# SBUF placement of the FFN-phase buffers: base offsets, seven-product weight parts, normalised activations and gate temporaries

A Trainium2 kernel in raw Bass, reviewed for correctness before it was run.

## The reference

~~~python
import numpy as np
import jax, jax.numpy as jnp
from jax import lax
D_MODEL = 1024
BATCH = 1
SEQ = 512
DEPTH = 1
HEAD_DIM = 64
NSA_HEADS = 8
NSA_KV_GROUPS = 2
NSA_HPG = NSA_HEADS // NSA_KV_GROUPS
CMP_BLOCK = 32
CMP_STRIDE = 16
CMP_HIDDEN = 256
SEL_BLOCK = 64
SEL_TOPK = 16
NSA_WINDOW = 512
Q_BLOCK = 128
FORCE_SCORE = 1e6
DIL_GROUPS = ((128, 1), (512, 4), (2048, 16))
DIL_HPG = 4
DIL_HEADS = DIL_HPG * len(DIL_GROUPS)
DIL_BLOCK = 128
D_FF = -(-8 * D_MODEL // (3 * 256)) * 256
NSA_Q = NSA_HEADS * HEAD_DIM
NSA_KV = 3 * 2 * NSA_KV_GROUPS * HEAD_DIM
NSA_GATE = NSA_HEADS * 3
DIL_QKV = 3 * DIL_HEADS * HEAD_DIM
MERGE_GATE = 2 * D_MODEL
IN_SPLITS = tuple(int(c) for c in np.cumsum([NSA_Q, NSA_KV, NSA_GATE, DIL_QKV]))
D_IN = NSA_Q + NSA_KV + NSA_GATE + DIL_QKV + MERGE_GATE
NSA_OUT = NSA_HEADS * HEAD_DIM
DIL_OUT = DIL_HPG * HEAD_DIM
N_ALIBI = NSA_HEADS + DIL_HEADS
EPS = 1e-6
NEG_INF = -1e30
TINY = 1e-30
kernel_name = "hybrid_nsa_dilated_alibi_trunk"
def rmsnorm(x, g):
    xf = x.astype(jnp.float32)
    y = xf * lax.rsqrt(jnp.mean(xf * xf, axis=-1, keepdims=True) + EPS)
    return (y * g.astype(jnp.float32)).astype(x.dtype)
def alibi_slopes():
    k = jnp.arange(1, N_ALIBI + 1, dtype=jnp.float32)
    s = jnp.exp2(-8.0 * k / N_ALIBI)
    d0 = s[:DIL_HPG]
    d1 = s[DIL_HPG:2 * DIL_HPG]
    nsa = s[2 * DIL_HPG:2 * DIL_HPG + NSA_HEADS]
    d2 = s[2 * DIL_HPG + NSA_HEADS:]
    return nsa, (d0, d1, d2)
def masked_softmax(s, mask):
    s = jnp.where(mask, s, NEG_INF)
    m = jnp.max(s, axis=-1, keepdims=True)
    e = jnp.where(mask, jnp.exp(s - m), 0.0)
    l = jnp.sum(e, axis=-1, keepdims=True)
    lt = jnp.maximum(l, TINY)
    return e / lt, (m + jnp.log(lt))[..., 0]
def compress(kv, pe, w1, w2):
    B, S, G, hd = kv.shape
    n_c = (S - CMP_BLOCK) // CMP_STRIDE + 1
    idx = jnp.arange(n_c)[:, None] * CMP_STRIDE + jnp.arange(CMP_BLOCK)[None, :]
    blk = kv[:, idx] + pe[:, None, :]
    blk = blk.transpose(0, 1, 3, 2, 4).reshape(B, n_c, G, CMP_BLOCK * hd)
    return jax.nn.silu(blk @ w1) @ w2
def nsa_attention(q, kvs, gates, pe_k, pe_v, w_ck1, w_ck2, w_cv1, w_cv2, slopes):
    B, S, H, hd = q.shape
    G, Hg = NSA_KV_GROUPS, NSA_HPG
    k_cmp, v_cmp = kvs[:, :, 0, 0], kvs[:, :, 0, 1]
    k_slc, v_slc = kvs[:, :, 1, 0], kvs[:, :, 1, 1]
    k_win, v_win = kvs[:, :, 2, 0], kvs[:, :, 2, 1]
    kc = compress(k_cmp, pe_k, w_ck1, w_ck2)
    vc = compress(v_cmp, pe_v, w_cv1, w_cv2)
    n_c = kc.shape[1]
    n_s = S // SEL_BLOCK
    n_top = min(SEL_TOPK, n_s)
    c_start = jnp.arange(n_c) * CMP_STRIDE
    pos_c = (c_start + CMP_BLOCK - 1).astype(jnp.float32)
    s_start = jnp.arange(n_s) * SEL_BLOCK
    overlap = jnp.clip(jnp.minimum(c_start[:, None] + CMP_BLOCK, s_start[None, :] + SEL_BLOCK)
                       - jnp.maximum(c_start[:, None], s_start[None, :]), 0).astype(jnp.float32) / CMP_BLOCK
    kb = k_slc.reshape(B, n_s, SEL_BLOCK, G, hd).transpose(0, 3, 1, 2, 4)
    vb = v_slc.reshape(B, n_s, SEL_BLOCK, G, hd).transpose(0, 3, 1, 2, 4)
    pad_w = ((0, 0), (NSA_WINDOW, 0), (0, 0), (0, 0))
    kw = jnp.pad(k_win, pad_w)
    vw = jnp.pad(v_win, pad_w)
    qs = (q * (hd ** -0.5)).reshape(B, S, G, Hg, hd)
    gs = gates.reshape(B, S, G, Hg, 3)
    m = slopes.reshape(G, Hg)[:, :, None, None]
    bi = jnp.arange(B)[:, None, None, None]
    gi = jnp.arange(G)[None, :, None, None]
    j = jnp.arange(n_s)
    def block(i):
        s0 = i * Q_BLOCK
        qb = lax.dynamic_slice_in_dim(qs, s0, Q_BLOCK, axis=1)
        gb = lax.dynamic_slice_in_dim(gs, s0, Q_BLOCK, axis=1)
        t = s0 + jnp.arange(Q_BLOCK)
        tf = t.astype(jnp.float32)
        sc = jnp.einsum('bqghd,bngd->bghqn', qb, kc).astype(jnp.float32)
        dc = tf[:, None] - pos_c[None, :]
        pc, _ = masked_softmax(sc - m * dc, dc >= 0)
        o_c = jnp.einsum('bghqn,bngd->bqghd', pc, vc)
        imp = jnp.einsum('bghqn,nj->bgqj', pc, overlap)
        jt = t // SEL_BLOCK
        valid = j[None, :] <= jt[:, None]
        forced = (j[None, :] == 0) | (j[None, :] == jt[:, None]) | (j[None, :] == jt[:, None] - 1)
        score = jnp.where(forced, FORCE_SCORE, jnp.where(valid, imp, -1.0))
        top, idx = lax.top_k(score, n_top)
        ks = kb[bi, gi, idx]
        vs = vb[bi, gi, idx]
        pos_s = idx[..., None] * SEL_BLOCK + jnp.arange(SEL_BLOCK)
        ds = (t[:, None, None] - pos_s).astype(jnp.float32)
        mask_s = ((top >= 0)[..., None] & (ds >= 0)).reshape(B, G, 1, Q_BLOCK, n_top * SEL_BLOCK)
        ss = jnp.einsum('bqghd,bgqnld->bghqnl', qb, ks).astype(jnp.float32)
        ss = ss.reshape(B, G, Hg, Q_BLOCK, n_top * SEL_BLOCK)
        ps, _ = masked_softmax(ss - m[None] * ds.reshape(B, G, 1, Q_BLOCK, n_top * SEL_BLOCK), mask_s)
        o_s = jnp.einsum('bghqk,bgqkd->bqghd', ps, vs.reshape(B, G, Q_BLOCK, n_top * SEL_BLOCK, hd))
        kwb = lax.dynamic_slice_in_dim(kw, s0, Q_BLOCK + NSA_WINDOW, axis=1)
        vwb = lax.dynamic_slice_in_dim(vw, s0, Q_BLOCK + NSA_WINDOW, axis=1)
        pos_w = s0 - NSA_WINDOW + jnp.arange(Q_BLOCK + NSA_WINDOW)
        dw = t[:, None] - pos_w[None, :]
        mask_w = (dw >= 0) & (dw < NSA_WINDOW) & (pos_w[None, :] >= 0)
        sw = jnp.einsum('bqghd,bkgd->bghqk', qb, kwb).astype(jnp.float32)
        pw, _ = masked_softmax(sw - m * dw.astype(jnp.float32), mask_w)
        o_w = jnp.einsum('bghqk,bkgd->bqghd', pw, vwb)
        o = gb[..., 0:1] * o_c + gb[..., 1:2] * o_s + gb[..., 2:3] * o_w
        return o.reshape(B, Q_BLOCK, H * hd)
    out = lax.map(block, jnp.arange(S // Q_BLOCK))
    return out.transpose(1, 0, 2, 3).reshape(B, S, H * hd)
def dilated_group(q, k, v, window, dil, slopes):
    B, S, Hg, hd = q.shape
    L = S // dil
    steps = window // dil
    c = DIL_BLOCK
    nb = -(-L // c)
    Lp = nb * c
    def sub(a):
        a = a.reshape(B, L, dil, Hg, hd).transpose(0, 2, 3, 1, 4)
        return jnp.pad(a, ((0, 0), (0, 0), (0, 0), (0, Lp - L), (0, 0)))
    def band(a):
        ap = jnp.pad(sub(a), ((0, 0), (0, 0), (0, 0), (c, 0), (0, 0)))
        prev = ap[:, :, :, :Lp].reshape(B, dil, Hg, nb, c, hd)
        cur = ap[:, :, :, c:].reshape(B, dil, Hg, nb, c, hd)
        return jnp.concatenate([prev, cur], axis=4)
    qs = (sub(q) * (hd ** -0.5)).reshape(B, dil, Hg, nb, c, hd)
    kband, vband = band(k), band(v)
    s = jnp.einsum('brhnqd,brhnkd->brhnqk', qs, kband).astype(jnp.float32)
    qi = jnp.arange(c)
    ki = jnp.arange(2 * c)
    delta = qi[:, None] + c - ki[None, :]
    k_abs = jnp.arange(nb)[:, None] * c - c + ki[None, :]
    mask = (delta >= 0)[None] & (delta <= steps)[None] & (k_abs[:, None, :] >= 0)
    bias = slopes[:, None, None, None] * (delta * dil).astype(jnp.float32)[None, None]
    p, lse = masked_softmax(s - bias, mask)
    o = jnp.einsum('brhnqk,brhnkd->brhnqd', p, vband).reshape(B, dil, Hg, Lp, hd)[:, :, :, :L]
    o = o.transpose(0, 3, 1, 2, 4).reshape(B, S, Hg, hd)
    lse = lse.reshape(B, dil, Hg, Lp)[..., :L].transpose(0, 3, 1, 2).reshape(B, S, Hg)
    return o, lse
def setup_inputs(seed: int = 0) -> dict:
    key = jax.random.key(seed)
    ks = jax.random.split(key, 16)
    def nrm(k, shape, fan):
        return jax.random.normal(k, shape, jnp.float32) * (fan ** -0.5)
    def gain(k, shape):
        return 1.0 + 0.01 * jax.random.normal(k, shape, jnp.float32)
    return {
        "x": jax.random.normal(ks[0], (BATCH, SEQ, D_MODEL), jnp.float32),
        "norm_mix": gain(ks[1], (DEPTH, D_MODEL)),
        "w_in": nrm(ks[2], (DEPTH, D_MODEL, D_IN), D_MODEL),
        "pe_k": 0.1 * jax.random.normal(ks[3], (DEPTH, CMP_BLOCK, HEAD_DIM), jnp.float32),
        "pe_v": 0.1 * jax.random.normal(ks[4], (DEPTH, CMP_BLOCK, HEAD_DIM), jnp.float32),
        "w_ck1": nrm(ks[5], (DEPTH, CMP_BLOCK * HEAD_DIM, CMP_HIDDEN), CMP_BLOCK * HEAD_DIM),
        "w_ck2": nrm(ks[6], (DEPTH, CMP_HIDDEN, HEAD_DIM), CMP_HIDDEN),
        "w_cv1": nrm(ks[7], (DEPTH, CMP_BLOCK * HEAD_DIM, CMP_HIDDEN), CMP_BLOCK * HEAD_DIM),
        "w_cv2": nrm(ks[8], (DEPTH, CMP_HIDDEN, HEAD_DIM), CMP_HIDDEN),
        "w_up_nsa": nrm(ks[9], (DEPTH, NSA_OUT, D_MODEL), NSA_OUT),
        "w_up_dil": nrm(ks[10], (DEPTH, DIL_OUT, D_MODEL), DIL_OUT),
        "w_out": nrm(ks[11], (DEPTH, D_MODEL, D_MODEL), D_MODEL),
        "norm_ffn": gain(ks[12], (DEPTH, D_MODEL)),
        "w_ffn_in": nrm(ks[13], (DEPTH, D_MODEL, 2 * D_FF), D_MODEL),
        "w_ffn_out": nrm(ks[14], (DEPTH, D_FF, D_MODEL), D_FF),
        "norm_final": gain(ks[15], (D_MODEL,)),
    }
def reference(x, norm_mix, w_in, pe_k, pe_v, w_ck1, w_ck2, w_cv1, w_cv2, w_up_nsa, w_up_dil,
              w_out, norm_ffn, w_ffn_in, w_ffn_out, norm_final):
    B, S, D = x.shape
    slopes_nsa, slopes_dil = alibi_slopes()
    for l in range(DEPTH):
        h = rmsnorm(x, norm_mix[l])
        proj = h @ w_in[l]
        q_a, kv_a, g_a, qkv_b, g_m = jnp.split(proj, IN_SPLITS, axis=-1)
        q_a = q_a.reshape(B, S, NSA_HEADS, HEAD_DIM)
        kv_a = kv_a.reshape(B, S, 3, 2, NSA_KV_GROUPS, HEAD_DIM)
        g_a = jax.nn.sigmoid(g_a).reshape(B, S, NSA_HEADS, 3)
        y_a = nsa_attention(q_a, kv_a, g_a, pe_k[l], pe_v[l], w_ck1[l], w_ck2[l],
                            w_cv1[l], w_cv2[l], slopes_nsa)
        qkv_b = qkv_b.reshape(B, S, 3, len(DIL_GROUPS), DIL_HPG, HEAD_DIM)
        outs, lses = [], []
        for gidx, (window, dil) in enumerate(DIL_GROUPS):
            o_g, lse_g = dilated_group(qkv_b[:, :, 0, gidx], qkv_b[:, :, 1, gidx],
                                       qkv_b[:, :, 2, gidx], window, dil, slopes_dil[gidx])
            outs.append(o_g)
            lses.append(lse_g)
        wts = jax.nn.softmax(jnp.stack(lses, axis=-1), axis=-1)
        y_b = jnp.sum(jnp.stack(outs, axis=-1) * wts[..., None, :], axis=-1).reshape(B, S, DIL_OUT)
        gate_a, gate_b = jnp.split(jax.nn.sigmoid(g_m), 2, axis=-1)
        merged = gate_a * (y_a @ w_up_nsa[l]) + gate_b * (y_b @ w_up_dil[l])
        x = x + (merged @ w_out[l]).astype(x.dtype)
        h = rmsnorm(x, norm_ffn[l])
        gt, up = jnp.split(h @ w_ffn_in[l], 2, axis=-1)
        x = x + ((jax.nn.silu(gt) * up) @ w_ffn_out[l]).astype(x.dtype)
    return rmsnorm(x, norm_final)
_drawn_inputs = setup_inputs
def setup_inputs(seed=0):
    import zlib
    import numpy as np
    out = dict(_drawn_inputs(seed))
    spreads = {}
    factors = {'norm_mix': 8.0, 'pe_k': 8.0, 'pe_v': 10.514, 'norm_ffn': 33.077, 'norm_final': 32.717}
    for name, (base, spread) in spreads.items():
        noise = np.random.default_rng([zlib.crc32(name.encode()), seed]).standard_normal(out[name].shape)
        drawn = base * np.exp(spread * noise) if base else spread * noise
        out[name] = __import__('jax').numpy.asarray(drawn.astype(out[name].dtype))
    for name, factor in factors.items():
        out[name] = (out[name] * factor).astype(out[name].dtype)
    return out
~~~

## The kernel before

This version passed the check below.

Parts that the change does not touch are left out, as marked.

~~~python
from contextlib import ExitStack
import concourse.bass as bass
from concourse import mybir
F32 = mybir.dt.float32
F32R = mybir.dt.float32r
I32 = mybir.dt.int32
ALU = mybir.AluOpType
ACT = mybir.ActivationFunctionType
AX = mybir.AxisListType
P = 128
D = 1024
S = 512
KC = D // P
TT = S // P
HD = 64
NH = 8
NG = 3
DIL = (1, 4, 16)
FF = 2816
FT = FF // P
SEVEN = tuple(range(5, 22))
T_AT = (1, 2, 3, 0)
CMP = 32
PP = 16
CH = 256
EPS = 1e-6
NEG = -1e30
TINY = 1e-30
QSCALE = HD ** -0.5
SLOPE = [2.0 ** (-8.0 * k / 20) for k in range(1, 21)]
SLOPE_DIL = [SLOPE[0:4], SLOPE[4:8], SLOPE[16:20]]
SLOPE_NSA = SLOPE[8:16]
C_Q, C_KC, C_KS, C_VS, C_KW, C_VW = 0, 512, 768, 896, 1024, 1152
C_QB, C_GM = 1304, 3608
VA_N = 280
U_CMP, U_QB, U_KB, U_VB, U_QA, U_KA, U_VA, U_GM, U_UP, U_WO, U_IN, U_OUT = 0, 1, 4, 7, 10, 12, 13, 14, 22, 26, 30, 52
N_UNITS = U_OUT + FT // 2
SLOT = KC * VA_N
TILES = [(u, a) for u in range(U_UP) for a in range(4 if u in (7, 8, 9, 13) else 2)]
FIRST_TILE = {u: TILES.index((u, 0)) for u in range(U_UP)}
LAST_TILE = {u: max(n for n, t in enumerate(TILES) if t[0] == u) for u in range(U_UP)}
NSA_STEPS = [((0, 3),), ((0, 0), (0, 2)), ((0, 1), (1, 1)), ((1, 3),), ((1, 0), (1, 2))]
NSA_N = 4 * len(NSA_STEPS)
B_OFF = [0, 128, 384, 640]
DIL_STEPS = [(0, (1, 2)), (0, (3, 0)), (1, (0, 1, 2, 3)), (2, (0, 1, 2, 3))]
BESIDE_DIL_SCORES = (3, 3, 3, 4)
BESIDE_MERGE = 2
BESIDE_DIL_OUT = (0, 1, 1, 1)
BESIDE_CMP = (3, 1, 0, 0, 2, 0, 0, 0, 1)
HALVES_NSA = (4, 2)
def sevens(u):
    return sum(v < u for v in SEVEN)
def plains(u):
    return u - sevens(u)
def schedule():
    jobs = [("tile", n) for n in range(FIRST_TILE[U_QB + 2] + 1)]
    jobs.append(("cmp_hidden", 0))
    jobs += [("tile", n) for n in range(FIRST_TILE[U_QB + 2] + 1, FIRST_TILE[U_KB])]
    jobs.append(("cmp_spin", 0))
    jobs += [("tile", n) for n in range(FIRST_TILE[U_KB], FIRST_TILE[U_KB + 1])]
    jobs.append(("cmp_kv", 0))
    jobs += [("tile", n) for n in range(FIRST_TILE[U_KB + 1], FIRST_TILE[U_VB])]
    tile = iter(range(FIRST_TILE[U_VB], len(TILES)))
    def beside(count):
        jobs.extend(("tile", next(tile)) for _ in range(count))
    for m in range(4):
        jobs.append(("dil_scores", m))
        beside(BESIDE_DIL_SCORES[m])
    jobs.append(("dil_merge", 0))
    beside(BESIDE_MERGE)
    for m in range(4):
        jobs.append(("dil_turn", m))
        beside(BESIDE_DIL_OUT[m])
        jobs += [("dil_scores", 4 + m), ("dil_out", m)]
    beside(BESIDE_CMP[0])
    jobs.append(("dil_merge", 1))
    beside(BESIDE_CMP[1])
    jobs.append(("cmp_scores", 0))
    beside(BESIDE_CMP[2])
    jobs.append(("dil_turn", 4))
    beside(BESIDE_CMP[3])
    jobs.append(("cmp_scale", 0))
    beside(BESIDE_CMP[4])
    jobs += [("dil_turn", 5), ("dil_out", 4)]
    beside(BESIDE_CMP[5])
    jobs.append(("cmp_turn", 0))
    jobs += [("dil_turn", 6), ("dil_out", 5)]
    beside(BESIDE_CMP[6])
    jobs += [("dil_turn", 7), ("dil_out", 6)]
    beside(BESIDE_CMP[7])
    jobs.append(("dil_out", 7))
    halves = []
    def parts(count):
        for _ in range(count):
            n, k = halves.pop(0)
            jobs.append(("part", (n, k)))
            if k:
                jobs.append(("evac", n))
                if TILES[n][1] == 0:
                    jobs.append(("next_unit", TILES[n][0] + 1))
    jobs += [("parts_of_k", 0), ("parts_of_q", 0)]
    beside(BESIDE_CMP[8])
    halves = [(n, 4 * h) for n in tile for h in range(2)]
    jobs += [("scores", 0), ("scores", 1), ("reduce", 0), ("exps", 0), ("reduce", 1), ("exps", 1), ("scale", 0), ("scale", 1),
             ("parts_of_q", 1)]
    parts(HALVES_NSA[0])
    for n in range(2, NSA_N + 2, 2):
        more = n < NSA_N
        if more:
            jobs += [("scores", n), ("scores", n + 1)]
        jobs.append(("turn", n - 2))
        if more:
            jobs += [("reduce", n), ("exps", n)]
        parts(1)
        if more:
            jobs.append(("scale", n))
        if n % 5 == 1:
            jobs.append(("out", n - 2))
        jobs.append(("turn", n - 1))
        if more:
            jobs += [("reduce", n + 1), ("exps", n + 1)]
        parts(1)
        if more:
            jobs.append(("scale", n + 1))
            if n in (6, 10):
                jobs.append(("parts_of_q", (n + 2) // 4))
        if n % 5 != 1:
            jobs.append(("out", n - 2))
        jobs.append(("out", n - 1))
    parts(HALVES_NSA[1])
    assert not halves
    return jobs
SCHEDULE = schedule()
WARM_UP = 7
TILE_BANK = {}
for _at, (_job, _n) in enumerate(SCHEDULE):
    if _job == "tile":
        TILE_BANK[_n] = 4 + _n if _n < 2 else 6 + _n % 2
    elif _job == "part":
        TILE_BANK[_n[0]] = 7
_nsa = [_n[0] for _job, _n in SCHEDULE if _job == "part"]
TILE_BANK[_nsa[0]], TILE_BANK[_nsa[-1]] = 6, 3
def by_act(n):
    return U_VB <= TILES[n][0] < U_QA or TILES[n][0] == U_VA
def evac_count(n):
    return sum(by_act(v) == by_act(n) for v in range(LAST_TILE[U_CMP] + 1, n + 1))
def unit_parts(u):
    if u == U_CMP:
        return 0, KC * 256
    if u == U_VA:
        return 2, KC * VA_N
    if U_QA <= u < U_KA:
        return 4, KC * 256
    if U_UP <= u < U_WO:
        return 3, 6 * 256
    return 2, KC * 256
def raw_count(u):
    return 16 * sum(unit_parts(v)[0] for v in range(u % 2, u + 1, 2))
def trunk(nc, x, norm_mix, w_in, pe_k, pe_v, w_ck1, w_ck2, w_cv1, w_cv2, w_up_nsa, w_up_dil,
          w_out, norm_ffn, w_ffn_in, w_ffn_out, norm_final, out, scratch):
    with ExitStack() as ctx:
        def sem(name):
            return ctx.enter_context(nc.semaphore(name))
        def at(name, shape, offset, dt=F32):
            return nc.alloc_sbuf_tensor_at(name, [P, *shape], dt, offset=offset)
        A = BASE
        E = A + 32768
        Fo = E + 26624
        B = Fo + 10240
        C = B + 6 * 4 * SLOT
        Dd = C + 16384
        G = Dd + 36864
        H = G + 4 * 4400
        nhi, nlo = (at(f"n_{k}", [KC, S], A + o, F32R) for k, o in (("hi", 0), ("lo", 16384)))
        raw = [at(f"w_raw{i}", [SLOT], B + 4 * SLOT * i) for i in range(2)]
        whi = [at(f"w_hi{i}", [SLOT], B + 4 * SLOT * (2 + i), F32R) for i in range(2)]
        wlo = [at(f"w_lo{i}", [SLOT], B + 4 * SLOT * (4 + i), F32R) for i in range(2)]
        qa = at("qa", [4, S], C)
        ka = at("ka", [2, S], C + 8192)
        va = at("va", [TT, 256], C + 12288)
        vnat = [at(f"v_nat{g}", [TT, 256], C + 4096 * (g + 1)) for g in (1, 2)]
        qb = at("qb", [6, S], Dd)
        kb = at("kb", [6, S], Dd + 12288)
        vb = at("vb", [NG, TT, 256], Dd + 24576)
        gm = at("gm", [16, S], Dd)
        wck = [at("wck_k", [PP, CH], C), at("wck_v", [PP, CH], Dd + 12288)]
        xs = at("xs", [TT, D], E)
        xsq = at("xsq", [2, D], E + 16384)
        xsq_dve = at("xsq_dve", [4, 512], Fo)
        blk = [at(f"blk_{k}", [PP, 2, CMP], E + 4096 * i) for i, k in enumerate("kv")]
        dp = at("dil_p", [2, 1920], E)
        dbias = at("dil_bias", [4, 512], E + 15360)
        khl = at("k_parts", [2, 2, S], E + 8192, F32R)
        qhl = [at("q_parts0", [2, S], Dd + 32768, F32R), at("q_parts1", [2, S], E + 20480, F32R)]
        nbias = [at("nsa_bias0", [2, S], H + 14464), at("nsa_bias1", [2, S], E + 16384)]
        npt = at("nsa_probs_t", [2, 2, 512], Fo)
        sp = [at(f"probs{i}", [2, 512], E + 4096 * i) for i in range(2)]
        cbias = at("cmp_bias", [TT, NH, CMP], H + 4096)
        yhi, ylo = (at(f"y_{k}", [6, S], E + o, F32R) for k, o in (("hi", 0), ("lo", 12288)))
        pt = at("probs_t", [2, 2, 512], Fo)
        ident = at("ident", [P], G)
        dist = at("dist", [S], G + 512, I32)
        cmask = at("cmask", [S], G + 2560)
        mask0 = at("mask0", [256], G + 4608)
        mask2 = at("mask2", [P], G + 5632)
        distc = at("distc", [TT, CMP], G + 6144, I32)
        maskc = at("maskc", [TT, CMP], G + 6656)
        pct = [at(f"pc_t{g}", [S], G + 7168 + 2048 * g) for g in range(2)]
        hs = at("hs", [2, 2, 2 * CMP], G + 11264)
        hrows = at("h_rows", [CH], H + 5120)
        kc = at("kc", [2 * CMP], G + 12288)
        vc = at("vc", [2, HD], G + 4608)
        vcst = at("vc_stack", [4, 2, HD], G + 5120)
        w2k = at("w2k", [2, 2, HD], G + 13056)
        w2v = at("w2v", [2, HD], G + 14080)
        crows = at("crows", [P], G + 14592)
        cst = at("cst", [2, 32], G + 15104)
        cvec = at("cvec", [48], G + 15360)
        gate = at("gate", [TT, NH * 3], G + 15552)
        st = at("st", [4, 8], G + 15936)
        ust = at("ust", [2, 4, TT], G + 16064)
        dm = at("dm", [NG, TT, 4], G + 16192)
        tok = at("tok", [TT, 2, 4], G + 16416)
        dmx = at("dmx", [3, TT, 2], G + 16544)
        de = at("de", [NG, TT, 2], G + 16640)
        dz = at("dz", [NG, TT, 2], G + 16736)
        dw = at("dw", [NG, TT, 2], G + 16832)
        dwl = at("dwl", [2, TT, 2], G + 16928)
        rrow = at("rrow", [S], H + 12288)
        ones = at("ones", [P], G + 17024)
        rhalf = at("rhalf", [2, TT], H + 14368)
        ctmp = at("cmp_tmp", [2, S], Fo)
        ya = at("ya", [4, S], H)
        yb = at("yb", [2, S], H + 8192)
        sc = at("cmp_p", [TT, NH, CMP], H)
        th = at("tanh_h", [CH], H + 4096)
        mhi, mlo = nhi, nlo
        x2 = at("x2", [TT, D], C)
        hhi, hlo = (at(f"h_{k}", [KC, S], Dd + o, F32R) for k, o in (("hi", 0), ("lo", 16384)))
        mt = at("merge_tmp", [2, 3, S], Fo - 2048)
        actt = at("act_t", [FT, S], A)
        ahi, alo = (at(f"a_{k}", [2, 2, S], A + 45056 + o, F32R) for k, o in (("hi", 0), ("lo", 8192)))
        tg = at("tanh_g", [2, S], A + 61440)
        tm = at("gate_mul", [2, S], A + 65536)
        gfin = at("gfin", [D], G + 512)
        ss_end = at("ss_end", [2], G + 16416)
        sq = at("square", [D], H)
        gs = at("gate_scaled", [2, S], H + 4096)
        xg = at("xg", [TT, D], Dd)
        ahi7 = [[at(f"wa_hi{j}", [KC, P], o, F32R), at(f"wa22_hi{j}", [4, P], o2, F32R)]
                for j, o, o2 in ((0, Dd + 32768, G + 4608), (1, H, G + 8704))]
        alo7 = [[at(f"wa_lo{j}", [KC, P], o, F32R), at(f"wa22_lo{j}", [4, P], o2, F32R)]
                for j, o, o2 in ((0, H + 8192, G + 6656), (1, H + 14464, G + 10752))]
        shi7, slo7 = ([r[j][:, 0:2048].rearrange("p (b k n) -> p b k n", b=4, k=4) for j in range(2)] for r in (whi, wlo))
        s7 = [at(f"weight_sums{j}", [4, 4, P], B + 4 * SLOT * (4 + j)) for j in range(2)]
        thi = at("t_hi", [4, 4, 256], C, F32R)
        tlo = at("t_lo", [4, 4, 256], A + 45056, F32R)
        t7 = at("t_sums", [4, 4, 256], A + 45056)
        m1u4u3 = at("m1_u4_u3", [3, 256], G + 12800)
        u2s = at("u2", [256], A + 65536 + 3072)
        x2_kept = nc.dram_tensor("x2_kept", (S, D), F32, kind="Internal").ap()
        twin = [ctx.enter_context(nc.psum_tensor(f"bank{i}", [P, 2, 512], F32)) for i in range(4)]
        ps = [twin[i // 2][:, i % 2, :] for i in range(8)]
        x_in = [sem(f"x_in{q}") for q in range(4)]
        first_raw = [sem(f"first_raw{q}") for q in range(4)]
        second_hi, second_lo, ss_dve = sem("second_hi"), sem("second_lo"), sem("ss_dve")
        pe_rows_in = sem("pe_rows_in")
        rows_in, w2_in, gfin_in, x2_in = sem("rows_in"), sem("w2_in"), sem("gfin_in"), sem("x2_in")
        wck_in = [sem("wck_k_in"), sem("wck_v_in")]
        raw_full = [sem("raw_full0"), sem("raw_full1")]
        hi_done, lo_done, w_used = sem("hi_done"), sem("lo_done"), sem("w_used")
        pool_step, consts_ready = sem("pool_step"), sem("consts_ready")
        dve_step = sem("dve_step")
        rows_turned, cvec_ready = sem("rows_turned"), sem("cvec_ready")
        pe_rows_turned, codes_ready, ss_added = sem("pe_rows_turned"), sem("codes_ready"), sem("ss_added")
        ss_ready, n_turned, n_hi, n_lo = (sem(k) for k in ("ss_ready", "n_turned", "n_hi", "n_lo"))
        first_hi, first_lo = (sem(k) for k in ("first_hi", "first_lo"))
        r_ready, r_spread, rrow_ready, ones_ready = (
            sem(k) for k in ("r_ready", "r_spread", "rrow_ready", "ones_ready"))
        cmp_tile_evac, rhalf_ready = sem("cmp_tile_evac"), sem("rhalf_ready")
        tile_ready, tile_evac_act, tile_evac_dve = (sem(k) for k in ("tile_ready", "tile_evac_act", "tile_evac_dve"))
        gm_tanh = sem("gm_tanh")
        cmp_tile_ready, blk_zeroed, blk_same, blk_cross, h_ready, h_tanh, h_rows_ready, h_spun, hs_ready = (
            sem(k) for k in ("cmp_tile_ready", "blk_zeroed", "blk_same", "blk_cross", "h_ready",
                              "h_tanh", "h_rows_ready", "h_spun", "hs_ready"))
        kv_ready, kv_evac = sem("kv_ready"), sem("kv_evac")
        v_rows_out = [sem("v_rows1_out"), sem("v_rows2_out")]
        v_rows_in = [sem("v_rows1_in"), sem("v_rows2_in")]
        ds_ready, ds_max, ds_exp, dstat_out, dstat_in, de_sub, de_exp, dw_ready, dw_out, dw_in = (
            sem(k) for k in ("ds_ready", "ds_max", "ds_exp", "dstat_out", "dstat_in", "de_sub", "de_exp",
                             "dw_ready", "dw_out", "dw_in"))
        dp_ready, dt_ready, dt_evac, do_ready, do_evac = (
            sem(k) for k in ("dp_ready", "dt_ready", "dt_evac", "do_ready", "do_evac"))
        cs_ready, cs_added, cs_sub, cs_exp, cp_ready, ct_ready, pct_ready = (
            sem(k) for k in ("cs_ready", "cs_added", "cs_sub", "cs_exp", "cp_ready", "ct_ready", "pct_ready"))
        cbias_ready, vc_zeroed, vc_ready = (sem(k) for k in ("cbias_ready", "vc_zeroed", "vc_ready"))
        gate_tanh, gate_ready = sem("gate_tanh"), sem("gate_ready")
        s_ready, s_max, s_exp, p_ready, t_ready, t_evac, o_ready, y_evac = (
            sem(k) for k in ("s_ready", "s_max", "s_exp", "p_ready", "t_ready", "t_evac", "o_ready", "y_evac"))
        k_hi, k_lo, q_hi, q_lo = (sem(k) for k in ("k_hi", "k_lo", "q_hi", "q_lo"))
        y_hi, y_lo = sem("y_hi"), sem("y_lo")
        t_made, t1_made, t_hi, t_lo, x2_out, x2_back = (
            sem(k) for k in ("t_made", "t1_made", "t_hi", "t_lo", "x2_out", "x2_back"))
        wa_hi, wa_lo, s_sums, m_done, s_hi, s_lo, m1_out, u2_made, u4u3_made, g_sums, up_sums = (
            sem(k) for k in ("wa_hi", "wa_lo", "s_sums", "m_done", "s_hi", "s_lo", "m1_out", "u2_made", "u4u3_made",
                             "g_sums", "up_sums"))
        ab_ready, m_sum, m_hi, m_lo = (sem(k) for k in ("ab_ready", "m_sum", "m_hi", "m_lo"))
        wo_ready, x2_sum, x2_ss, h_turned, h_hi, h_lo = (
            sem(k) for k in ("wo_ready", "x2_sum", "x2_ss", "h_turned", "h_hi", "h_lo"))
        gu_ready, g_scaled, gu_tanh, gt_mul, gu_free = (
            sem(k) for k in ("gu_ready", "g_scaled", "gu_tanh", "gt_mul", "gu_free"))
        a_hi, a_lo, fo_ready, x3_sum, x3_ss, fin_ready, out_done = (
            sem(k) for k in ("a_hi", "a_lo", "fo_ready", "x3_sum", "x3_ss", "fin_ready", "out_done"))
        xg_ready, x3_early, r3_ready, last_ready, eps_ready, part_ready, root_ready = (
            sem(k) for k in ("xg_ready", "x3_early", "r3_ready", "last_ready", "eps_ready", "part_ready", "root_ready"))
        def slot_view(ring, u, k, n):
            return ring[u % 2][:, 0:k * n].rearrange("p (k n) -> p k n", k=k)
        def unit_used(u):
            if u == U_CMP:
                return cmp_tile_ready, 2
            if u < U_UP:
                return tile_ready, LAST_TILE[u] - 1
            if u < U_WO:
                return ab_ready, 2 * (u - U_UP) + 2
            if u < U_IN - 1:
                return w_used, u - U_WO + 1
            return wo_ready, 2 * TT
        def last_parts():
            whole = [(t, slice(512 * half, 512 * half + 512), ps[2 * t + half][:]) for t in range(TT) for half in range(2)]
            return whole[:7] + [(3, slice(512 + 256 * q, 768 + 256 * q), ps[q][:, 0:256]) for q in range(2)]
        def rows_of(g):
            return slice(HD * g, HD * g + HD)
        def nsa_segments(n):
            c, found = 0, []
            for b, i in NSA_STEPS[n % 5]:
                found.append((b, i, c, P * (i + 1)))
                c += P * (i + 1)
            return found
        v_rows = [nc.dram_tensor(f"v_rows{g}", (S, 256), F32, kind="Internal").ap() for g in (1, 2)]
        def blk_part(eng, a, g, s):
            rows = slice(HD * s, HD * s + HD)
            src = ctmp[HD * g:HD * g + HD, a, :].rearrange("p (s q c) -> p s q c", s=2, q=8)[:, s]
            code = cvec[rows, 16 + PP * a:32 + PP * a].rearrange("p (b q) -> p b q", q=8)
            for b in range(2):
                ins = eng.tensor_tensor(
                    blk[a][rows, 8 * b:8 * b + 8, g, 0:31], src[:, :, b:b + 31],
                    code[:, b, :].unsqueeze(2).to_broadcast([HD, 8, 31]), ALU.add)
            return ins
        def multiplied(u):
            return (m_done, 7 * sevens(u) + 7) if u in SEVEN else (gu_ready, plains(u) + 2)
        block = ctx.enter_context(nc.Block())
        @block.sync
        def _(sp_):
            w_in_v = w_in[0].rearrange("(k p) n -> p k n", p=P)
            def load(u):
                if u >= 2:
                    sp_.wait_ge(lo_done, u - 1)
                full = raw_full[u % 2]
                if u < U_UP:
                    dst = slot_view(raw, u, KC, VA_N if u == U_VA else 256)
                    if U_QA <= u < U_KA:
                        cuts = [(128 * h + HD * t, 128 * h + HD * t + HD, C_Q + 256 * t + 128 * (u - U_QA) + HD * h)
                                for h in range(2) for t in range(2)]
                    elif u == U_KA:
                        cuts = [(0, 128, C_KS), (128, 256, C_KW)]
                    elif u == U_VA:
                        cuts = [(0, 128, C_VS), (128, VA_N, C_VW)]
                    else:
                        c = C_KC if u == U_CMP else C_QB + 256 * (u - U_QB) if u < U_QA else C_GM + 256 * (u - U_GM)
                        for k in (0, 4):
                            sp_.dma_start(dst[:, k:k + 4, :], w_in_v[:, k:k + 4, c:c + 256]).then_inc(full, 16)
                        return
                    for a, b, c in cuts:
                        sp_.dma_start(dst[:, :, a:b], w_in_v[:, :, c:c + b - a]).then_inc(full, 16)
                elif u < U_WO:
                    cols = slice(256 * (u - U_UP), 256 * (u - U_UP) + 256)
                    dst = slot_view(raw, u, 6, 256)
                    for t in range(2):
                        src = w_up_nsa[0, 256 * t:256 * t + 256, cols].rearrange("(j d) n -> d j n", d=HD)
                        sp_.dma_start(dst[HD * t:HD * t + HD, 0:4, :], src).then_inc(full, 16)
                    src = w_up_dil[0, :, cols].rearrange("(t p) n -> p t n", p=P)
                    sp_.dma_start(dst[:, 4:6, :], src).then_inc(full, 16)
                else:
                    dst = slot_view(raw, u, 2, D)
                    for k in range(2):
                        r = 256 * (u - U_WO) + P * k if u < U_IN else 256 * (u - U_OUT) + P * k
                        w = w_out if u < U_IN else w_ffn_out
                        sp_.dma_start(dst[:, k, :], w[0, r:r + P, :]).then_inc(full, 16)
            x_v = x[0].rearrange("(t p) d -> p t d", p=P)
            for q in range(4):
                if q >= 2:
                    sp_.wait_ge(x_in[q - 2], 16)
                sp_.dma_start(xs[:, :, 256 * q:256 * q + 256], x_v[:, :, 256 * q:256 * q + 256]).then_inc(x_in[q], 16)
                sp_.dma_start(slot_view(raw, U_CMP, KC, 256)[:, 2 * q:2 * q + 2, :],
                              w_in_v[:, 2 * q:2 * q + 2, C_KC:C_KC + 256]).then_inc(first_raw[q], 16)
            load(1)
            def dil_merge(half):
                sp_.wait_ge(ds_exp, 4 * half + 4)
                for g in (1, 2):
                    d = scratch[half][g - 1]
                    sp_.dma_start(d.rearrange("(p r) e -> p r e", r=4), dm[:, g, :, :]).then_inc(dstat_out, 16)
                sp_.wait_ge(dstat_out, 32 * half + 32)
                for g in (1, 2):
                    sp_.dma_start(tok[:, :, g - 1, :],
                                  scratch[half][g - 1].rearrange("(i p) e -> p i e", p=P)).then_inc(dstat_in, 16)
                sp_.wait_ge(dw_ready, half + 1)
                for g in (1, 2):
                    sp_.dma_start(scratch[half][g + 1].rearrange("(i p) e -> p i e", p=P),
                                  dw[:, g, :, :]).then_inc(dw_out, 16)
                sp_.wait_ge(dw_out, 32 * half + 32)
                for g in (1, 2):
                    sp_.dma_start(dwl[:, g - 1, :, :],
                                  scratch[half][g + 1].rearrange("(p r) e -> p r e", r=4)).then_inc(dw_in, 16)
            load(2)
            def load_wck(kv, w):
                sp_.dma_start(wck[kv][:], w[0].rearrange("(a p) n -> p a n", p=P)).then_inc(wck_in[kv], 16)
            load_wck(0, w_ck1)
            def permute_rows(g):
                sp_.wait_ge(tile_evac_act, evac_count(LAST_TILE[U_VB + g]))
                sp_.dma_start(v_rows[g - 1].rearrange("(i p) n -> p i n", p=P), vnat[g - 1][:]).then_inc(v_rows_out[g - 1], 16)
                sp_.wait_ge(v_rows_out[g - 1], 16)
                sp_.dma_start(vb[:, g, :, :], v_rows[g - 1].rearrange("(t r) n -> t r n", r=4)).then_inc(v_rows_in[g - 1], 16)
            for job, n in SCHEDULE:
                if job == "part" and n[1] == 0 and TILES[n[0]][1] == 0:
                    load(TILES[n[0]][0] + 2)
                elif job == "tile" and n and TILES[n][1] == 0:
# ... lines 427 to 480 left out
        def _(pool):
# ... lines 482 to 522 left out
            pool.wait_ge(lo_done, U_IN + 3)
            h_f, l_f = hhi[:].bitcast(F32), hlo[:].bitcast(F32)
            first, second = slice(0, 4), slice(4, 8)
            early, late = slice(0, 256), slice(256, 512)
# ... lines 527 to 553 left out
        def _(act):
# ... lines 555 to 731 left out
            for t in range(TT):
                for half in range(2):
                    act.wait_ge(h_turned, 2 * t + half + 1)
                    for k in range(4 * half, 4 * half + 4):
                        ins = act.activation(hhi[:, k, P * t:P * t + P], ps[2 * t + half][:, P * (k % 4):P * (k % 4) + P],
                                             ACT.Copy, scale=cvec[:, 8 + k:9 + k])
                    ins.then_inc(h_hi, 1)
# ... lines 739 to 771 left out
            def tanh_gate(u):
                s = u % 2
                act.wait_ge(g_scaled, u + 1)
                act.activation(tm[:, 0, :], gs[:, s, :], ACT.Silu).then_inc(gu_tanh, 1)
            def part_of_t(n, b):
                if b:
                    act.wait_ge(t_made, n + 1)
                else:
                    act.wait_ge(t1_made, 3)
                act.copy(thi[:, T_AT[b]], t7[:, T_AT[b]]).then_inc(t_hi, 1)
            unit_hi(1)
            square_x2(2)
# ... lines 784 to 861 left out
        def _(dve):
# ... lines 863 to 949 left out
            split_lo(U_CMP + 2)
            def turned_lo(lo, hi, bank, gain, t, half, done):
                for k in range(4 * half, 4 * half + 4):
                    ins = dve.scalar_tensor_tensor(
                        out=lo[:, k, P * t:P * t + P], in0=bank[:, P * (k % 4):P * (k % 4) + P],
                        scalar=gain[:, k:k + 1], in1=hi[:, k, P * t:P * t + P].bitcast(F32),
                        op0=ALU.mult, op1=ALU.subtract)
                ins.then_inc(done, 1)
# ... lines 958 to 974 left out
            def nsa_bias(j):
                for r in range(2):
                    ins = dve.scalar_tensor_tensor(out=nbias[j % 2][:, r, :], in0=dist[:], scalar=-SLOPE_NSA[j + 4 * r],
                                                   in1=cmask[:], op0=ALU.mult, op1=ALU.add)
                link(ins)
# ... lines 980 to 1131 left out
            def reduce(n):
# ... lines 1133 to 1137 left out
                for r in range(2):
                    dve.wait_ge(s_ready, 2 * n + r + 1)
                    for k, (b, i, c, w) in enumerate(segments):
                        v = len(segments) * r + k
                        ins = dve.tensor_tensor_reduce(
                            sp[n % 2][:, r, c:c + w], ps[2 * (n % 2) + r][:, c:c + w], nbias[n // 5 % 2][:, r, 384 - P * i:512],
                            -1.0, -NEG, ALU.add, ALU.min, ust[:, n % 2, 0, v:v + 1])
                    ins.then_inc(s_max, 1)
# ... lines 1146 to 1246 left out
            def h_low(t):
                for half in range(2):
                    dve.wait_ge(h_hi, 2 * t + half + 1)
                    turned_lo(hlo, hhi, ps[2 * t + half], cvec[:, 8:16], t, half, h_lo)
            for t in range(TT):
                residual(t, 0.5, wo_ready, x2_sum)
# ... lines 1253 to 1292 left out
            def scaled_gate(u):
                s = u % 2
                if u in SEVEN:
# ... lines 1296 to 1300 left out
                    dve.wait_ge(g_sums, k + 1)
                    dve.tensor_tensor(gs[:, s, :], ps[4 * s][:], rrow[:], ALU.mult).then_inc(g_scaled, 1)
                    dve.tensor_tensor(up_sum(u), up_sum(u), m1u4u3[:, 2:3, :].to_broadcast([P, 2, 256]),
                                      ALU.add).then_inc(up_sums, 1)
                else:
                    dve.wait_ge(gu_ready, plains(u) + 2)
                    dve.tensor_tensor(gs[:, s, :], ps[4 * s][:], rrow[:], ALU.mult).then_inc(g_scaled, 1)
            def gated(u):
                s = u % 2
# ... lines 1310 to 1312 left out
                up = up_sum(u) if u in SEVEN else halves(ps[4 * s + 1][:])
                dve.tensor_tensor(halves(actt[:, u, :]), up, halves(tm[:, 0, :]), ALU.mult).then_inc(gu_free, 1)
            unit_lo(1)
            dve.wait_ge(x2_ss, TT)
# ... lines 1317 to 1325 left out
            t1 = t7[:, T_AT[0]]
            dve.tensor_tensor(t1, hhi[:, 0:4, 256:512].bitcast(F32), hhi[:, 0:4, 0:256].bitcast(F32),
                              ALU.subtract).then_inc(t1_made, 1)
            dve.wait_ge(t1_made, 1)
            dve.tensor_tensor(t1, t1, hlo[:, 0:4, 256:512].bitcast(F32), ALU.add).then_inc(t1_made, 1)
            dve.wait_ge(t1_made, 2)
            dve.tensor_tensor(t1, t1, hlo[:, 0:4, 0:256].bitcast(F32), ALU.subtract).then_inc(t1_made, 1)
            scaled_gate(2)
            gated(2)
# ... lines 1335 to 1337 left out
            def part_of_t_lo(n):
                b = t_order[n]
                dve.wait_ge(t_hi, n + 1)
                at_b = T_AT[b]
                dve.tensor_tensor(tlo[:, at_b], t7[:, at_b], thi[:, at_b].bitcast(F32), ALU.subtract).then_inc(t_lo, 1)
            part_of_t_lo(0)
            part_of_t_lo(1)
# ... lines 1345 to 1443 left out
        def _(pe):
# ... lines 1445 to 1553 left out
            def dil_scores(n):
# ... lines 1555 to 1560 left out
                for i in tiles:
                    lo = P * (i - 1) if g == 0 and i else P * i
                    w = P * (i + 1) - lo
                    for hh in range(2):
                        rows = slice(HD * hh, HD * hh + HD)
                        ins = pe.matmul(ps[hh][:, c:c + w], qb[rows, 2 * g + t, P * i:P * i + P],
                                        kb[rows, 2 * g + t, lo:lo + w], start=True, stop=True)
                        if i == tiles[-1]:
                            ins.then_inc(ds_ready, 1)
# ... lines 1570 to 1717 left out
            for f in range(KC):
# ... lines 1719 to 1726 left out
                w = [slot_view(r, u, 6, 256) for r in (whi, wlo)]
                for k, (lo, hi) in ((1, (4, 6)), (0, (0, 4))):
                    if f == 0 and k:
                        pe.wait_ge(y_lo, 2)
                    for c in range(lo, hi):
                        if f == 0 and c == 3:
                            pe.wait_ge(y_lo, 3)
                        ins = split_product(ps[2 * (f % 2) + k][:], [v[:, c, P * (f % 2):P * (f % 2) + P] for v in w],
                                            (yhi[:, c, :], ylo[:, c, :]), c == lo, c == hi - 1)
                ins.then_inc(ab_ready, 1)
            def to_tokens(act_pairs, w_pairs, tiles, first, last, done, between=None, halves=(0, 1), ended=()):
# ... lines 1738 to 1769 left out
            def ffn_first():
                pe.wait_ge(hi_done, U_IN + 1)
                pe.wait_ge(lo_done, U_IN + 1)
                for tokens, ready in ((slice(0, 256), TT), (slice(256, S), 2 * TT)):
                    for half in range(2):
                        for k in range(KC):
                            if half == 0 and k % 4 == 0:
                                pe.wait_ge(h_lo, ready if k or ready == TT else ready - 1)
                            w = [slot_view(r, 0, KC, 256)[:, k, P * half:P * half + P] for r in (whi, wlo)]
                            ins = split_product(ps[half][:, tokens], w, (hhi[:, k, tokens], hlo[:, k, tokens]),
                                                k == 0, k == KC - 1)
                        if ready == TT and half == 0:
                            turn_x2(TT - 1)
                ins.then_inc(gu_ready, 1)
            def plain_unit(u, between=None):
# ... lines 1785 to 1788 left out
                for half in range(2):
                    for k in range(KC):
                        w = [slot_view(r, s, KC, 256)[:, k, P * half:P * half + P] for r in (whi, wlo)]
                        ins = split_product(ps[4 * s + half][:], w, (hhi[:, k, :], hlo[:, k, :]), k == 0, k == KC - 1)
                        if between and half == 0 and k == 4:
                            between()
                ins.then_inc(gu_ready, 1)
            def seven_unit(u):
# ... lines 1797 to 1799 left out
                def product(bank, c, w, x_):
# ... lines 1801 to 1803 left out
                    ins.then_inc(m_done, 1)
                def plain(lo, hi):
                    return [v[s][0][:, lo:hi, :] for v in (ahi7, alo7)]
                def summed(b):
                    return [v[s][:, b] for v in (shi7, slo7)]
                def turned(lo, tokens):
                    return [v[:, lo:lo + 4, tokens] for v in (hhi, hlo)]
                def mixed(b):
                    return [v[:, T_AT[b]] for v in (thi, tlo)]
                pe.wait_ge(wa_lo, 2 * k + 2)
                pe.wait_ge(gu_free, u + 1)
# ... lines 1815 to 1881 left out
BASE = 16512
_INS = ['x', 'norm_mix', 'w_in', 'pe_k', 'pe_v', 'w_ck1', 'w_ck2', 'w_cv1', 'w_cv2', 'w_up_nsa', 'w_up_dil',
        'w_out', 'norm_ffn', 'w_ffn_in', 'w_ffn_out', 'norm_final']
def kernel(**inputs):
# ... lines 1886 to 1891 left out
    for name in _INS:
        a = _np.ascontiguousarray(inputs[name])
        arrays[f"in_{name}_dram"] = a
        args.append(nc.dram_tensor(f"in_{name}_dram", a.shape, _mybir.dt.from_np(a.dtype), kind="ExternalInput").ap())
    args.append(nc.dram_tensor("out_0_dram", (1, S, D), F32, kind="ExternalOutput").ap())
    args.append([[nc.dram_tensor(f"scratch_{half}_{k}", (S, 4 if k < 2 else 2), F32, kind="Internal").ap()
                  for k in range(4)] for half in range(2)]
                + [[nc.dram_tensor(f"scratch_r{k}", (S,), F32, kind="Internal").ap() for k in range(2)]])
# ... lines 1900 to 1903 left out
~~~

## The change

The change moves the second half of the on-chip memory map by 64 bytes and repacks the buffers that live during the feed-forward phase. The unused `tg` is dropped and `tm` shrinks to the one row in use, which leaves room in the A region for the first `wa_hi` buffer. `hhi`/`hlo`, `thi`, `gs` and the other `wa` parts slide by 64 bytes, and `nsa_bias0` and `wa_lo1` step back by 64 so that the map still ends at the same address. No instruction or semaphore is altered.

~~~diff
--- before.py
+++ after.py
@@ -165,9 +165,9 @@
             return nc.alloc_sbuf_tensor_at(name, [P, *shape], dt, offset=offset)
         A = BASE
         E = A + 32768
         Fo = E + 26624
-        B = Fo + 10240
+        B = Fo + 10240 + 64
         C = B + 6 * 4 * SLOT
         Dd = C + 16384
         G = Dd + 36864
         H = G + 4 * 4400
@@ -191,9 +191,9 @@
         dp = at("dil_p", [2, 1920], E)
         dbias = at("dil_bias", [4, 512], E + 15360)
         khl = at("k_parts", [2, 2, S], E + 8192, F32R)
         qhl = [at("q_parts0", [2, S], Dd + 32768, F32R), at("q_parts1", [2, S], E + 20480, F32R)]
-        nbias = [at("nsa_bias0", [2, S], H + 14464), at("nsa_bias1", [2, S], E + 16384)]
+        nbias = [at("nsa_bias0", [2, S], H + 14400), at("nsa_bias1", [2, S], E + 16384)]
         npt = at("nsa_probs_t", [2, 2, 512], Fo)
         sp = [at(f"probs{i}", [2, 512], E + 4096 * i) for i in range(2)]
         cbias = at("cmp_bias", [TT, NH, CMP], H + 4096)
         yhi, ylo = (at(f"y_{k}", [6, S], E + o, F32R) for k, o in (("hi", 0), ("lo", 12288)))
@@ -235,26 +235,25 @@
         sc = at("cmp_p", [TT, NH, CMP], H)
         th = at("tanh_h", [CH], H + 4096)
         mhi, mlo = nhi, nlo
         x2 = at("x2", [TT, D], C)
-        hhi, hlo = (at(f"h_{k}", [KC, S], Dd + o, F32R) for k, o in (("hi", 0), ("lo", 16384)))
+        hhi, hlo = (at(f"h_{k}", [KC, S], Dd + 64 + o, F32R) for k, o in (("hi", 0), ("lo", 16384)))
         mt = at("merge_tmp", [2, 3, S], Fo - 2048)
         actt = at("act_t", [FT, S], A)
         ahi, alo = (at(f"a_{k}", [2, 2, S], A + 45056 + o, F32R) for k, o in (("hi", 0), ("lo", 8192)))
-        tg = at("tanh_g", [2, S], A + 61440)
-        tm = at("gate_mul", [2, S], A + 65536)
+        tm = at("gate_mul", [1, S], A + 65600)
         gfin = at("gfin", [D], G + 512)
         ss_end = at("ss_end", [2], G + 16416)
         sq = at("square", [D], H)
-        gs = at("gate_scaled", [2, S], H + 4096)
+        gs = at("gate_scaled", [2, S], H + 4160)
         xg = at("xg", [TT, D], Dd)
         ahi7 = [[at(f"wa_hi{j}", [KC, P], o, F32R), at(f"wa22_hi{j}", [4, P], o2, F32R)]
-                for j, o, o2 in ((0, Dd + 32768, G + 4608), (1, H, G + 8704))]
+                for j, o, o2 in ((0, A + 61504, G + 4608), (1, H + 64, G + 8704))]
         alo7 = [[at(f"wa_lo{j}", [KC, P], o, F32R), at(f"wa22_lo{j}", [4, P], o2, F32R)]
-                for j, o, o2 in ((0, H + 8192, G + 6656), (1, H + 14464, G + 10752))]
+                for j, o, o2 in ((0, H + 8256, G + 6656), (1, H + 14400, G + 10752))]
         shi7, slo7 = ([r[j][:, 0:2048].rearrange("p (b k n) -> p b k n", b=4, k=4) for j in range(2)] for r in (whi, wlo))
         s7 = [at(f"weight_sums{j}", [4, 4, P], B + 4 * SLOT * (4 + j)) for j in range(2)]
-        thi = at("t_hi", [4, 4, 256], C, F32R)
+        thi = at("t_hi", [4, 4, 256], C + 64, F32R)
         tlo = at("t_lo", [4, 4, 256], A + 45056, F32R)
         t7 = at("t_sums", [4, 4, 256], A + 45056)
         m1u4u3 = at("m1_u4_u3", [3, 256], G + 12800)
         u2s = at("u2", [256], A + 65536 + 3072)
~~~

## The check

The check is the build for the chip, then a run in the instruction-level simulator with its race detector on. The run must end, and the outputs must be finite and agree with the reference within bounds. The ways it can end:

A. it passes
B. a data race: two accesses to the same memory (SBUF, PSUM or DRAM) that nothing orders, a PSUM bank conflict among them
C. a semaphore race: a wait that different increments can meet, or an increment or clear that is not ordered with a wait and can change what the wait sees
D. deadlock or hang: instructions wait on each other for ever, whether the build finds the cycle, the simulator stops, or the run times out
E. NaN or inf turns up in an output or on the way
F. wrong values: finite, but they differ from the reference by more than the check allows
G. a read of memory that was never written or still holds another tile's data, or an access out of bounds
H. the build refuses the kernel: no space, an operand or instruction that the hardware rules do not allow, or a check of the builder such as low-precision accumulation
I. the chip stops the program with an error

## The review, before the run

Only offsets and one shape change, and the unused `tg` goes, so the risk is a new overlap that the existing semaphores were not written to order.

**Bases.** `SLOT` is 2240, so the weight ring takes 53760 bytes. A = 16512, B = 86208, C = 139968, Dd = 156352, G = 193216 and H = 210816. The last four follow B up by 64.

**Top of memory.** `nsa_bias0` and `wa_lo1` run from H+14400 to H+18496 = 229312, the same end as before and below 224 KiB (229376). `rhalf` ends at H+14400, so it only touches them. Safe.

**A region.**
- `actt` ends at A+45056, and `t7`/`tlo`/`ahi`/`alo` end at A+61440.
- `wa_hi0` is A+61504..65600, `tm` A+65600..67648, and `u2s` A+68608..69632.
- These are disjoint. Older tenants such as `npt`, `pt` and `mt` belong to attention and merge, which PE finishes before the FFN.
- Visible uses of `tm` take row 0 only. The old row 1 already lay partly on `u2s`. No visible line uses `tg`.

**C and Dd regions.**
- `thi` is C+64..C+16448, so its tail sits in Dd..Dd+64. `hhi` now starts at Dd+64, so the two only abut.
- `hlo` ends at Dd+32832, over the first 64 bytes of `q_parts0`, which is dead after NSA. The old `wa_hi0` at Dd+32768 was moved away.
- `xg` at Dd now meets the tail of `thi`. It is a closing-stage buffer, and the reloaded `x2` must already wait for `thi`. Probably safe.

**H region, the least trusted.**
- `wa_hi1` is H+64..4160 and `gs` is H+4160..8256.
- `wa_lo0` is `[KC, P]` fp32, 4096 bytes, at H+8256, so it ends at H+12352.
- `rrow = at("rrow", [S], H + 12288)` is not moved. Before, `wa_lo0` ended exactly where `rrow` starts. Now they share H+12288..12352.
- The shared bytes are `wa_lo0[k=7, n=112..127]` and `rrow[0:16]`, on every partition.

Both are live together. `plain(lo, hi)` hands PE slices of `alo7[s][0]`, whose shape holds all eight `k` rows. The even-numbered seven units (u = 6, 8, … 20) refill buffer 0. For every unit, `scaled_gate` reads `dve.tensor_tensor(gs[:, s, :], ps[4 * s][:], rrow[:], ALU.mult)`. From unit 5 on, tokens 0–15 would be scaled by low-order weight residues instead of the inverse RMS. Their gates collapse, and most of their FFN contribution is lost.

**Does anything order the pair?** Nothing was written to, since the buffers were disjoint.
- PE waits `wa_lo, 2 * k + 2` at the head of a seven unit, so the parts of unit 6 must be ready before PE starts that unit.
- `scaled_gate(4)` waits only on `gu_ready`. That reports PE's plain product and has no need to wait for the parts of unit 6.
- If Pool writes `wa_lo`, its write is concurrent with DVE's reads of `rrow`.
- If DVE writes it, this is a same-engine read after write. This code guards such cases explicitly, for example `dve.wait_ge(t1_made, 1)` between two DVE operations on `t1`. The Trainium skill's VectorE page says that back-to-back DVE operations need a semaphore for this.
- The writer of `wa_lo` is in an omitted part. If an unrelated wait happens to order every pair, the result is finite but badly wrong values.

**Semaphore counts.** No wait or increment is touched, so deadlock and semaphore races are unlikely. No shape mismatch is visible, and all offsets are multiples of 4. The overlapped bytes are initialised and finite, so NaN is not expected.

Chances: A 4%, B 60%, C 1%, D 1%, E 1%, F 29%, G 1%, H 3%, I 0%.

Forecast: B

## The result

The version read memory that it had not written, or went out of bounds.

~~~text
RuntimeError: Attempt to read data for sbuf tensor rrow_116 (id: 73) accessed memory that's potentially conflicting with
  - wa_lo0_141 (line 165, 
~~~

## The repair

A later version passed the same check. Against the failing version:

~~~diff
--- before.py
+++ after.py
@@ -220,21 +220,21 @@
         st = at("st", [4, 8], G + 15936)
         ust = at("ust", [2, 4, TT], G + 16064)
         dm = at("dm", [NG, TT, 4], G + 16192)
         tok = at("tok", [TT, 2, 4], G + 16416)
         dmx = at("dmx", [3, TT, 2], G + 16544)
         de = at("de", [NG, TT, 2], G + 16640)
         dz = at("dz", [NG, TT, 2], G + 16736)
         dw = at("dw", [NG, TT, 2], G + 16832)
         dwl = at("dwl", [2, TT, 2], G + 16928)
-        rrow = at("rrow", [S], H + 12288)
+        rrow = at("rrow", [S], H + 12352)
         ones = at("ones", [P], G + 17024)
-        rhalf = at("rhalf", [2, TT], H + 14368)
+        rhalf = at("rhalf", [2, TT], G + 17536)
         ctmp = at("cmp_tmp", [2, S], Fo)
         ya = at("ya", [4, S], H)
         yb = at("yb", [2, S], H + 8192)
         sc = at("cmp_p", [TT, NH, CMP], H)
         th = at("tanh_h", [CH], H + 4096)
         mhi, mlo = nhi, nlo
         x2 = at("x2", [TT, D], C)
         hhi, hlo = (at(f"h_{k}", [KC, S], Dd + 64 + o, F32R) for k, o in (("hi", 0), ("lo", 16384)))
         mt = at("merge_tmp", [2, 3, S], Fo - 2048)
~~~

## Why

The fault is a 64-byte overlap between two buffers that are in use at the same time. The change moved the first low-part weight buffer up by 64 bytes:

`for j, o, o2 in ((0, H + 8256, G + 6656), (1, H + 14400, G + 10752))]`

It left the next buffer above where it was:

`rrow = at("rrow", [S], H + 12288)`

`wa_lo0` has shape `[KC, P]`, which is 8 × 128 fp32 values or 4096 bytes per partition. Before the change it ran from H+8192 to H+12288 and ended exactly where `rrow` begins. After the change it runs from H+8256 to H+12352. With H = 210816, that is 219072 to 223168, while `rrow` runs from 223104 to 225152. The shared bytes are 223104 to 223168, on every partition. They hold `rrow[0:16]` and also the last 16 columns of `wa_lo0` row `k` = 7.

Both buffers are in use in the feed-forward phase. `scaled_gate` reads all of `rrow` for every unit: `dve.tensor_tensor(gs[:, s, :], ps[4 * s][:], rrow[:], ALU.mult)`. `plain(lo, hi)` gives PE slices of `alo7[s][0]`. So `rrow` must outlive the writes into `wa_lo0`.

The message fits this order: `rrow` is filled, an instruction writes `wa_lo0` over its first 64 bytes, and a later instruction reads `rrow`. The simulator follows which tensor the bytes belong to and refuses the read. Hence "Attempt to read data for sbuf tensor rrow_116 (id: 73) accessed memory that's potentially conflicting with", followed by `wa_lo0_141`. The "line 165" in it agrees with the diff's numbering of `return nc.alloc_sbuf_tensor_at(name, [P, *shape], dt, offset=offset)`, the allocation helper. It therefore does not identify the writing instruction.

The repair's essential line is `rrow = at("rrow", [S], H + 12352)`. `rrow` now starts where `wa_lo0` ends, and it ends at H+14400, where `nsa_bias0` and `wa_lo1` begin. This removes the shared bytes, so it cures the fault and does not merely silence the check.

The second line, `rhalf = at("rhalf", [2, TT], G + 17536)`, follows from the first. `rhalf` occupied H+14368 to H+14400, which the moved `rrow` would now cover. Its new place starts where `ones` ends (G+17024 plus 512 bytes) and ends at G+17568, below H = G+17600. No line of the repair is unrelated.

The evidence does not settle which read of `rrow` was refused, or on which trip. The message is cut off, and the writers of `rrow` and `wa_lo0` are in omitted lines. The run shows that the ownership refusal was what got reported. No run of a build that moves `rrow` alone is shown.

## On a chip

The harm would be real on a chip. The two buffers share physical addresses, so after `wa_lo0` is written, the multiply by `rrow` would take weight residues for tokens 0 to 15; the values would be finite but wrong, with no error expected. This rests on the offsets and shapes in the code and was not run on a chip.

## The review in hindsight

The review found the cause: "Now they share H+12288..12352." Its arithmetic for `wa_lo0` and `rrow` was right, and it correctly called the H region the least trusted. It then chose B at 60% and gave G 1%.

The gap lies beside "The overlapped bytes are initialised and finite, so NaN is not expected." Nothing in the run contradicts that sentence, but initialisation was the only memory question asked there. Category G also covers a read of bytes that hold another buffer's data, and here the simulator refused such a read. The review's own account, that `rrow[0:16]` would be read back as `wa_lo` residues, describes that case exactly.

The same gap shows in "If an unrelated wait happens to order every pair, the result is finite but badly wrong values." An ordered write of `wa_lo0` followed by a read of `rrow` would be stopped at the read, before any output could be compared. Ordering the pair removes the race but not the refusal. `rrow` and `wa_lo0` come from separate `at(...)` calls, so they are separate tensors to the tool, and that was visible before any run.

## What to carry to other kernels

When a buffer in a hand-made memory map moves, compute its new end and compare it with the start of the next buffer, above all one that the change leaves in place. Buffers that used to abut have no slack, and moving a neighbour to make room can push it onto a third buffer, as `rrow` would have met `rhalf`. Two separately allocated tensors that overlap while both are live can be refused at the read as holding another tensor's data, so weigh that outcome as well as a race or wrong values.
